# A change to a kernel

A Trainium2 kernel in raw Bass. Each change is traced through the code before it is run; then its result is given, and at the end why.

## The inputs

From the reference program:

~~~python
D_MODEL = 1024
BATCH = 1
SEQ = 256
DEPTH = 1
N_MEM = 256
ATTN_GROUPS = ((128, 1), (512, 4), (2048, 16))
N_GROUPS = len(ATTN_GROUPS)
ATTN_HEADS = 8
HEAD_DIM = 64
ATTN_WIDTH = ATTN_HEADS * HEAD_DIM
Q_BLOCK = 128
CONV_WIDTH = D_MODEL
CONV_K = 3
ATTN_COLS = N_GROUPS * 3 * ATTN_WIDTH
IN_WIDTH = ATTN_COLS + 3 * CONV_WIDTH
N_BRANCHES = 2
MEM_HEADS = 4
MEM_HEAD_DIM = 128
MEM_WIDTH = MEM_HEADS * MEM_HEAD_DIM
N_EXPERTS = 32
TOP_K = 4
D_FF = D_MODEL
SWIGLU_LIMIT = 7.0
SWIGLU_ALPHA = 1.702
MOE_BLOCK = 128
EPS = 1e-6
NEG_INF = -1e30
kernel_name = "hybrid_dilated_attn_shortconv_moe"
_drawn_inputs = setup_inputs
def setup_inputs(seed: int = 0) -> dict:
    key = jax.random.key(seed)
    ks = jax.random.split(key, 26)
    nrm = lambda k, shape, fan_in: jax.random.normal(k, shape, jnp.float32) * (fan_in ** -0.5)
    gain = lambda k, shape: 1.0 + 0.02 * jax.random.normal(k, shape, jnp.float32)
    small = lambda k, shape: 0.01 * jax.random.normal(k, shape, jnp.float32)
    L, D, E = DEPTH, D_MODEL, N_EXPERTS
    return {
        "x": jax.random.normal(ks[0], (BATCH, SEQ, D), jnp.float32),
        "mem": jax.random.normal(ks[1], (BATCH, N_MEM, D), jnp.float32),
        "norm_mix": gain(ks[2], (L, D)),
        "w_in": nrm(ks[3], (L, D, IN_WIDTH), D),
        "conv_w": nrm(ks[4], (L, CONV_K, CONV_WIDTH), CONV_K),
        "w_branch_attn": nrm(ks[5], (L, ATTN_WIDTH, D), ATTN_WIDTH),
        "w_branch_conv": nrm(ks[6], (L, CONV_WIDTH, D), CONV_WIDTH),
        "w_gate": nrm(ks[7], (L, D, N_BRANCHES * D), D),
        "b_gate": small(ks[8], (L, N_BRANCHES * D)),
        "w_out": nrm(ks[9], (L, D, D), D),
        "norm_cross": gain(ks[10], (L, D)),
        "norm_mem": gain(ks[11], (L, D)),
        "w_cq": nrm(ks[12], (L, D, MEM_WIDTH), D),
        "w_ckv": nrm(ks[13], (L, D, 2 * MEM_WIDTH), D),
        "w_co": nrm(ks[14], (L, MEM_WIDTH, D), MEM_WIDTH),
        "norm_moe": gain(ks[15], (L, D)),
        "router_w": nrm(ks[16], (L, D, E), D),
        "router_b": small(ks[17], (L, E)),
        "w_exp_gate": nrm(ks[18], (L, E, D, D_FF), D),
        "b_exp_gate": small(ks[19], (L, E, D_FF)),
        "w_exp_up": nrm(ks[20], (L, E, D, D_FF), D),
        "b_exp_up": small(ks[21], (L, E, D_FF)),
        "w_exp_down": nrm(ks[22], (L, E, D_FF, D), D_FF),
        "b_exp_down": small(ks[23], (L, E, D)),
        "norm_final": gain(ks[24], (D,)),
    }
def setup_inputs(seed=0):
    import zlib
    import numpy as np
    out = dict(_drawn_inputs(seed))
    spreads = {}
    factors = {'b_gate': 3.524,
     'norm_cross': 8.0,
     'norm_mem': 3.294,
     'b_exp_gate': 37.405,
     'b_exp_up': 53.427,
     'b_exp_down': 34.773,
     'norm_final': 8.13,
     'norm_moe': 4.132,
     'router_b': 5.78}
    for name, (base, spread) in spreads.items():
        noise = np.random.default_rng([zlib.crc32(name.encode()), seed]).standard_normal(out[name].shape)
        drawn = base * np.exp(spread * noise) if base else spread * noise
        out[name] = jnp.asarray(drawn.astype(out[name].dtype))
    for name, factor in factors.items():
        out[name] = (out[name] * factor).astype(out[name].dtype)
    return out
~~~

## The kernel

This version passes the check below. Parts that the changes do not touch are left out, as marked.

~~~python
from contextlib import ExitStack
import numpy as np
import concourse.bass as bass
from concourse import mybir
F32 = mybir.dt.float32
I32 = mybir.dt.int32
ALU = mybir.AluOpType
ACT = mybir.ActivationFunctionType
AX_X = mybir.AxisListType.X
P = 128
T, D = 256, 1024
TT = T // P
DC = D // P
GROUPS, HEADS, HD = 3, 8, 64
# ... lines 15 to 17 left out
PAIRS = HEADS // 2
CONV_K = 3
MH, MHD = 4, 128
E, TOPK, FF = 32, 4, 1024
SLOTS = 64
# ... lines 23 to 28 left out
C_IDENT = 0
# ... lines 30 to 32 left out
C_SLOT = C_ONES + P
C_PICK = C_SLOT + 2 * SLOTS
C_SLOPE = C_PICK + 3 * SLOTS
C_ALL = C_SLOPE + HEADS
V_MEM, V_MIX, V_CROSS = 0, DC, 2 * DC
V_BGATE = 3 * DC
V_CONV = V_BGATE + 2 * DC
V_ALL = V_CONV + CONV_K * DC
def constants():
# ... lines 42 to 52 left out
    c[:, C_SLOT:C_SLOT + 2 * SLOTS] = np.tile(np.arange(SLOTS), 2)[None, :]
# ... lines 54 to 57 left out
def build(nc, io):
    ctx = ExitStack()
    with ctx:
        def sb(name, shape, dt=F32):
            return ctx.enter_context(nc.sbuf_tensor(name, shape, dt))
        def sem(name):
            return ctx.enter_context(nc.semaphore(name))
# ... lines 65 to 68 left out
        const = sb("const", [P, C_ALL])
        ident = const[:, C_IDENT:C_IDENT + P]
        h = sb("h", [P, TT, D])
        xT = sb("xT", [P, DC, T])
        ycT = sb("ycT", [P, DC, T])
        memT = ycT
        qk = sb("qk", [P, 2, GROUPS, PAIRS, T])
        v = sb("v", [P, GROUPS, TT, AW])
        gates = sb("gates", [P, 2, DC, T])
        kmT = sb("kmT", [P, MH, T])
        vm = sb("vm", [P, TT, MH * MHD])
# ... lines 80 to 82 left out
        vecs = sb("vecs", [P, V_ALL])
        small = sb("small", [P, 64])
        wr = sb("wr", [P, DC, E])
# ... lines 86 to 92 stand in the diff
                 .rearrange("p (c n) -> p c n", c=DC) for n in range(5)]
        spare = ring[:, 3 * SLOT_N + 5 * DC * 256:6 * SLOT_N]
        stage_q = spare[:, 0:2 * GROUPS * T].rearrange("p (u g t) -> p u g t", u=2, g=GROUPS)
# ... lines 96 to 104 left out
        qcT = flat_v[:, 0:MH * T].rearrange("p (m t) -> p m t", m=MH)
# ... lines 106 to 115 left out
        gate_w = flat_pt[:, 256:256 + TT * E].rearrange("p (a e) -> p a e", a=TT)
# ... lines 117 to 127 left out
        hdnT = region(512).rearrange("p (j s) -> p j s", j=4)
        y_sb = region(512)
        spread = region(2 * P).rearrange("p (a s) -> p a s", a=TT)
        spreadT = region(2 * P).rearrange("p (a t) -> p a t", a=TT)
# ... lines 132 to 137 stand in the diff
        def bank(b, lo=0, n=512):
            return ps[:, b * 512 + lo:b * 512 + lo + n]
        sumsq, var, std, rstd = (small[:, 2 * k:2 * k + 2] for k in range(4))
# ... lines 141 to 144 left out
        cmax, cneg, csum, cinv = (small[:, 22 + 8 * k:30 + 8 * k].rearrange("p (a m) -> p a m", a=TT)
                                  for k in range(4))
# ... lines 147 to 154 stand in the diff
        s_branch = sem("w_branch_loaded")
        s_wout = [sem(f"w_out_loaded{n}") for n in range(2)]
        s_cq, s_co = sem("w_cq_loaded"), sem("w_co_loaded")
        s_slot = [sem(f"expert_part_loaded{n}") for n in range(6)]
        s_bias = [sem(f"bias_loaded{n}") for n in range(2)]
        s_half = sem("first_half_used")
        s_zero = sem("zeros_written")
        s_dve = sem("vector_step")
        s_act = sem("scalar_step")
        s_vecT, s_vecs = sem("vec_turned"), sem("vec_ready")
        s_sq, s_var, s_std, s_nrm, s_trn, s_xT = (sem(n) for n in (
            "sumsq_ready", "var_ready", "std_ready", "normed_ready", "normed_turned", "xT_ready"))
        s_unit, s_evac = sem("projection_ready"), sem("projection_copied")
        s_stage, s_score, s_scread = sem("q_staged"), sem("scores_ready"), sem("scores_read")
        s_nmax, s_prob, s_ptp, s_pt = (sem(n) for n in (
            "max_ready", "prob_ready", "prob_turned", "probT_ready"))
        s_pv, s_ya = sem("attn_out_ready"), sem("ya_ready")
        s_xc, s_conv = sem("xc_used"), sem("conv_done")
        s_yat, s_yaT = sem("ya_turned"), sem("yaT_ready")
        s_mixp, s_mixread, s_mix = sem("branch_ready"), sem("branch_read"), sem("mix_ready")
        s_hp, s_h = sem("h_addend_ready"), sem("h_ready")
# ... lines 176 to 197 stand in the diff
        w_in_q = io["w_in"].rearrange("(c p) (q n) -> q p c n", p=P, n=256)
        w_gate_q = io["w_gate"].rearrange("(c p) (q n) -> q p c n", p=P, n=256)
        CONV0 = GROUPS * 3 * AW
        def cols(s, n=512):
            return slot(s)[:, 0:DC * n].rearrange("p (c n) -> p c n", c=DC)
# ... lines 203 to 205 left out
        def load_expert(sp, e, before=None):
            wg = io["w_exp_gate"][bass.ds(e, 1)].rearrange("e (p c) n -> p (e c) n", c=DC)
            wu = io["w_exp_up"][bass.ds(e, 1)].rearrange("e (p c) n -> p (e c) n", c=DC)
# ... lines 209 to 215 stand in the diff
            for k in range(6):
                sp.wait_ge(*free[k])
# ... lines 218 to 238 stand in the diff
            for n in range(2):
                sp.dma_start(rows(1 + n), io["w_branch_conv"].rearrange("(b c p) n -> b p c n", b=2, p=P)[n])\
                    .then_inc(s_branch, 16)
# ... lines 242 to 253 stand in the diff
                load_expert(sp, e, e)
            sp.wait_ge(s_rounds, 1)
            rounds = sp.value_load(rounds_i[0:1, 0:1], min_val=1, max_val=T // SLOTS)
# ... lines 257 to 260 left out
            for tt in range(TT):
                sp.wait_ge(s_out, tt + 1)
                sp.dma_start(io["out"][tt * P:(tt + 1) * P, :], outp[:, tt, :]).then_inc(s_store, 16)
            sp.wait_ge(s_store, 16 * TT)
        @block.gpsimd
        def _(pool):
            nc.gpsimd.memset(stage_q, 0.0).then_inc(s_zero, 1)
            nc.gpsimd.memset(conv_z[:, :, 0:CONV_K - 1], 0.0).then_inc(s_zero, 1)
# ... lines 269 to 286 stand in the diff
            with pool.If(rounds > 1):
# ... lines 288 to 299 stand in the diff
                for tt in range(TT):
                    pe.wait_ge(s_nrm, TT * k + tt + 1)
                    for c in range(DC):
                        last = nc.tensor.transpose(bank(4 + 2 * tt, c * P, P), normed[:, tt, c * P:(c + 1) * P], ident)
                    last.then_inc(s_trn, 1)
            def project_T(b, w, c0, src):
                for j in range(2):
                    for c in range(DC):
                        last = nc.tensor.matmul(bank(b, j * T, T), w[:, c, c0 + j * P:c0 + (j + 1) * P], src[:, c, :],
                                                start=(c == 0), stop=(c == DC - 1))
                return last
            def project(b, w, tt, src):
                for c in range(DC):
# ... lines 313 to 343 stand in the diff
                                     qk[:, 1, g, bass.ds(i, 1), :], start=True, stop=True)
                for g in range(GROUPS):
                    last = nc.tensor.matmul(bank(4, g * P, P), stage_q[:, u, g, 0:P],
                                            qk[:, 1, g, bass.ds(i, 1), 0:P], start=True, stop=True)
                last.then_inc(s_score, 1)
# ... lines 349 to 354 left out
            def attend(i, u):
                pe.wait_ge(s_pt, 2 * i + u + 1)
                for tt, (b0, kts) in enumerate(((2 * GROUPS, 1), (0, 2))):
                    for g in range(GROUPS):
                        for kt in range(kts):
                            last = nc.tensor.matmul(
                                bank(7, 256 + tt * HD, HD), probT[:, b0 + g * kts + kt, :],
                                v[:, g, kt, bass.ds(2 * HD * i + u * HD, HD)],
                                start=(g == 0 and kt == 0), stop=(g == GROUPS - 1 and kt == kts - 1))
                last.then_inc(s_pv, 1)
# ... lines 365 to 376 stand in the diff
                scores(i, 1)
# ... lines 378 to 384 left out
            pe.wait_ge(s_ya, FREE + HEADS)
            for j in range(4):
                for tt in range(TT):
                    last = nc.tensor.transpose(bank(2, j * T + tt * P, P), ya[:, tt, j * P:(j + 1) * P], ident)
            last.then_inc(s_yat, 1)
# ... lines 390 to 396 stand in the diff
                for c in range(4):
                    nc.tensor.matmul(bank(m % 2, 0, T), rows(0)[:, c, m * P:(m + 1) * P], yaT[:, c, :],
                                     start=(c == 0), stop=(c == 3))
                for c in range(DC):
# ... lines 401 to 417 stand in the diff
                                            start=True, stop=True)
# ... lines 419 to 433 left out
            for tt in range(TT):
                pe.wait_ge(s_co_t, tt + 1)
                for half in range(2):
# ... lines 437 to 440 left out
                    last.then_inc(s_hp, 1)
            pe.wait_ge(s_h, 2 * 2 * TT)
            for tt in range(TT):
# ... lines 444 to 450 stand in the diff
            for tt in range(TT):
                for c in range(DC):
                    last = nc.tensor.matmul(bank(6, tt * E, E), xT[:, c, tt * P:(tt + 1) * P], wr[:, c, :],
# ... lines 454 to 462 left out
            def gather(count):
                pe.wait_ge(s_pick, 2 * count)
                for c in range(DC):
                    for tt in range(TT):
# ... lines 467 to 474 stand in the diff
                for part in range(2):
                    pe.wait_ge(s_slot[k0 + part], 16 * count)
                    for j in range(4):
# ... lines 478 to 492 stand in the diff
                last.then_inc(s_sprt, 1)
                gather(gathers + 1)
                pe.wait_ge(s_hdn, count)
                pe.wait_ge(s_xg, gathers + 1)
                for j in range(4):
                    last = nc.tensor.transpose(bank(6, j * P, P),
                                               hdn.rearrange("p (n j) -> p j n", j=4)[:, j, :], ident)
# ... lines 500 to 506 stand in the diff
                        rs = slice(half * SLOTS, (half + 1) * SLOTS)
# ... lines 508 to 515 stand in the diff
            pe.wait_ge(s_rounds, 1)
            rounds = pe.value_load(rounds_i[0:1, 0:1], min_val=1, max_val=T // SLOTS)
            with pe.If(rounds > 1):
                with pe.Fori(1, rounds) as r:
                    gather((E + 1) * r + 1)
                    with pe.Fori(0, E // 2) as i:
                        for u in range(2):
# ... lines 523 to 531 stand in the diff
            act.dma_start(wr[:, :, :], io["router_w"].rearrange("(p c) e -> p c e", c=DC)).then_inc(s_wr, 16)
            act.dma_start(rb[:, :], io["router_b"].rearrange("(a e) -> a e", a=1).to_broadcast([P, E])).then_inc(s_wr, 16)
            act.dma_start(g_moe[:, :], io["norm_moe"].rearrange("(p c) -> p c", c=DC)).then_inc(s_wr, 16)
            def sumsq_std(k, src):
                for tt in range(TT):
                    nc.scalar.activation(normed[:, tt, :], src(tt), ACT.Square,
                                         accum_out=sumsq[:, tt:tt + 1]).then_inc(s_sq, 1)
                act.wait_ge(s_var, k + 1)
                nc.scalar.activation(std, var, ACT.Sqrt).then_inc(s_std, 1)
            def copy_unit(n, dst, src):
# ... lines 542 to 557 stand in the diff
                        if n < 2:
                            dst = qk[:, n, bass.ds(g, 1), 2 * j:2 * j + 2, :]
# ... lines 560 to 566 stand in the diff
                    nc.scalar.activation(prob[:, cs], prob[:, cs], ACT.Exp, bias=nmax[:, u, tt:tt + 1],
                                         scale=HD ** -0.5, accum_out=psum_[:, u, tt:tt + 1]).then_inc(s_prob, 1)
            def copy_probs(i, u):
# ... lines 570 to 582 stand in the diff
                copy_probs(i, 0)
# ... lines 584 to 586 left out
                for b in range(2):
                    act.wait_ge(s_unit, UNITS_A + 5 * i + 4 + b)
                    for j in range(2):
                        ins = nc.scalar.activation(gates[:, b, bass.ds(2 * i + j, 1), :],
                                                   bank(1 - b, j * T, T).rearrange("p (a t) -> p a t", a=1),
                                                   ACT.Sigmoid, bias=vecs[:, bass.ds(V_BGATE + b * DC + j + 2 * i, 1)])
# ... lines 593 to 602 stand in the diff
                    nc.scalar.activation(pc[:, tt, m, :], bank(2 + 2 * tt, m * T, T), ACT.Exp,
                                         bias=cneg[:, tt, m:m + 1], scale=MHD ** -0.5,
                                         accum_out=csum[:, tt, m:m + 1]).then_inc(s_ce, 1)
            for tt in range(TT):
# ... lines 607 to 609 left out
                act.wait_ge(s_cv, tt + 1)
# ... lines 611 to 620 stand in the diff
                act.wait_ge(s_sprt, FREE + count)
                nc.scalar.copy(spreadT, bank(7, 0, TT * P).rearrange("p (a t) -> p a t", a=TT)).then_inc(s_sprT, 1)
                act.wait_ge(s_ht, count)
                nc.scalar.copy(hdnT, bank(6).rearrange("p (j s) -> p j s", j=4)).then_inc(s_hT, 1)
                act.wait_ge(s_y, count)
                nc.scalar.copy(y_sb, bank(7)).then_inc(s_ysb, 1)
# ... lines 627 to 632 stand in the diff
                with act.Fori(1, rounds) as r:
# ... lines 634 to 641 stand in the diff
            steps = [0]
            def link(ins):
                steps[0] += 1
                ins.then_inc(s_dve, 1)
                dve.wait_ge(s_dve, steps[0])
            def norm(k, src, permuted=False):
                dve.wait_ge(s_sq, TT * (k + 1))
                nc.vector.tensor_scalar(var, sumsq, 1.0 / D, EPS, ALU.mult, ALU.add).then_inc(s_var, 1)
                dve.wait_ge(s_std, k + 1)
                link(nc.vector.reciprocal(rstd, std))
                for tt in range(TT):
                    dst, x = normed[:, tt, :], src(tt)
                    if permuted:
                        dst = dst.rearrange("t (c p) -> t c p", c=DC)
                        x = x.rearrange("t (p c) -> t c p", c=DC)
                    nc.vector.tensor_scalar(dst, x, rstd[:, tt:tt + 1], None, ALU.mult).then_inc(s_nrm, 1)
            def gained(k, dst, gain):
                for tt in range(TT):
                    dve.wait_ge(s_trn, TT * k + tt + 1)
                    nc.vector.tensor_tensor(dst[:, :, tt * P:(tt + 1) * P],
                                            bank(4 + 2 * tt, 0, D).rearrange("p (c t) -> p c t", c=DC),
                                            gain.rearrange("p (c o) -> p c o", o=1).to_broadcast([P, DC, P]),
                                            ALU.mult).then_inc(s_xT, 1)
            dve.nop().then_inc(s_scread, FREE)
            dve.nop().then_inc(s_ya, FREE)
# ... lines 667 to 678 stand in the diff
                        out=prob[:, cs], in0=const[:, C_DIST + cs.start:C_DIST + cs.stop], scalar=slope,
                        in1=bank(b, 0, cs.stop - cs.start), op0=ALU.mult, op1=ALU.add)
                ins.then_inc(s_scread, 1)
                dve.wait_ge(s_scread, FREE + 2 * i + u + 1)
                for tt, cs in ((0, slice(KEYS1, SCORES)), (1, slice(0, KEYS1))):
                    ins = nc.vector.tensor_reduce(rowmax[:, tt:tt + 1], prob[:, cs], AX_X, ALU.max)
                n(ins)
                nc.vector.tensor_scalar(nmax[:, u, :], rowmax, -HD ** -0.5, None, ALU.mult).then_inc(s_nmax, 1)
            def take_out(i, u, n):
# ... lines 688 to 690 left out
                for tt in range(TT):
# ... lines 692 to 697 stand in the diff
                k = [0]
                def n(ins):
                    k[0] += 1
                    ins.then_inc(s_dve, 1)
                    dve.wait_ge(s_dve, base + per * i + k[0])
                soft(i, 0, n)
# ... lines 704 to 710 stand in the diff
                for tap in range(CONV_K):
                    for j in range(2):
# ... lines 713 to 715 left out
                        if tap == 0:
                            ins = nc.vector.tensor_scalar(y, z, w, None, ALU.mult)
                        else:
                            ins = nc.vector.scalar_tensor_tensor(out=y, in0=z, scalar=w,
# ... lines 720 to 726 left out
            for m in range(DC):
                dve.wait_ge(s_mixp, m + 1)
                nc.vector.tensor_tensor(mix_a[:, m % 2, :], bank(m % 2, 0, T), gates[:, 0, m, :], ALU.mult)
                nc.vector.tensor_tensor(mix_b[:, m % 2, :], bank(m % 2, T, T), gates[:, 1, m, :], ALU.mult)\
                    .then_inc(s_mixread, 1)
# ... lines 732 to 737 stand in the diff
                    hh = h[:, tt, half * 512:(half + 1) * 512]
                    nc.vector.tensor_tensor(hh, bank(2 + 2 * half + tt), hh, ALU.add).then_inc(s_h, 1)
# ... lines 740 to 763 left out
            for tt in range(TT):
                ins = nc.vector.tensor_tensor(logit[:, tt, 0:E], bank(6, tt * E, E), rb[:, :], ALU.add)
            link(ins)
            for tt in range(TT):
                ins = nc.vector.max(top8[:, tt, :], logit[:, tt, 0:E])
# ... lines 769 to 771 left out
            for tt in range(TT):
                ins = nc.vector.match_replace(out=logit_r[:, tt, :], in_to_replace=wanted[:, tt, :],
# ... lines 774 to 780 left out
            link(nc.vector.tensor_tensor(gate_w[:, :, :], gate_w[:, :, :], chosen[:, :, :], ALU.mult))
            link(nc.vector.tensor_reduce(topsum, gate_w[:, :, :], AX_X, ALU.add))
# ... lines 783 to 789 stand in the diff
                                                     in1=chosen[:, tt, :], op0=ALU.add, op1=ALU.mult)
            link(ins)
# ... lines 792 to 803 left out
            def spreads(e):
                for tt in range(TT):
                    nc.vector.tensor_scalar(spread[:, tt, :], slots2, place[:, tt, bass.ds(e, 1)],
                                            gate_w[:, tt, bass.ds(e, 1)], ALU.is_equal, ALU.mult).then_inc(s_spr, 1)
            def take_gathered(gathers):
                dve.wait_ge(s_gat, gathers)
# ... lines 810 to 816 stand in the diff
                spreads(e)
                dve.wait_ge(s_gate, count)
                nc.vector.tensor_scalar(act_g, bank(4), LIMIT, None, ALU.min).then_inc(s_g, 1)
                dve.wait_ge(s_sig, count)
# ... lines 821 to 828 stand in the diff
            dve.wait_ge(s_rounds, 1)
# ... lines 830 to 834 left out
            rounds = dve.value_load(rounds_i[0:1, 0:1], min_val=1, max_val=T // SLOTS)
            with dve.If(rounds > 1):
                with dve.Fori(1, rounds) as r:
                    nc.vector.tensor_scalar(place[:, :, :], place[:, :, :], -float(SLOTS), None, ALU.add)\
                        .then_inc(s_route, 1)
                    dve.wait_ge(s_route, r)
# ... lines 841 to 844 left out
                            expert_body(2 * i + u, E * r + 2 * i + u + 1, (E + 1) * r + 2 * i + u + 1)
# ... lines 846 to 853 stand in the diff
                                               in1=g_fin, op0=ALU.mult, op1=ALU.mult).then_inc(s_out, 1)
_IN = ("x", "mem", "norm_mix", "w_in", "conv_w", "w_branch_attn", "w_branch_conv", "w_gate", "b_gate", "w_out",
       "norm_cross", "norm_mem", "w_cq", "w_ckv", "w_co", "norm_moe", "router_w", "router_b",
       "w_exp_gate", "b_exp_gate", "w_exp_up", "b_exp_up", "w_exp_down", "b_exp_down", "norm_final")
def kernel(**inputs):
# ... lines 859 to 861 left out
    arrays, io = {}, {}
# ... lines 863 to 870 left out
    for key, a in arrays.items():
        io[key[3:]] = nc.dram_tensor(key, a.shape, F32, kind="ExternalInput").ap()
    io["out"] = nc.dram_tensor("out_h", (T, D), F32, kind="ExternalOutput").ap()
# ... lines 874 to 876 left out
~~~

## The check

Each version is built for the chip and then run in the instruction-level simulator with its race detector on. The run must end, and the outputs must be finite and agree with the reference within bounds. A version can fail by a data race, a semaphore race, a deadlock, NaN or inf, wrong values, a read of memory that it has not written, or a refusal by the build. The simulator fills memory that was never written with NaN and refuses most reads of bytes that still belong to an earlier tile. The race detector takes semaphore waits and drains, with what follows from them, as order. Queue order serves between TensorE's matmuls and transposes, except in the row-tile case below; on another engine it does not order a compute instruction's write after an earlier compute instruction's read, whatever the distance. It also counts as data races, when nothing orders them, two engines on one PSUM bank and 32-partition quadrant, reads included; two matmuls from different row tiles of one tiling mode into one bank and quadrant; and two Pool instructions in which different Q7 cores both read or both write the same 16 partitions, the cores being counted from each operand's start partition. A wait on an engine's compute instruction covers its earlier compute instructions. Most reads of SBUF or PSUM bytes last written under another tensor's name are refused, padding included.

## Change 1, to the kernel above

~~~diff
--- before.py
+++ after.py
@@ -86,7 +86,7 @@
         rb = sb("rb", [P, E])
         g_moe = sb("g_moe", [P, DC])
         rounds_i = sb("rounds_i", [P, 1], I32)
-        mem_in = gates[:, :, :, :].rearrange("p a c t -> p (a c t)")[:, 0:TT * D].rearrange("p (a d) -> p a d", a=TT)
+        mem_in = v[:, :, :, :].rearrange("p g a n -> p (g a n)")[:, 0:TT * D].rearrange("p (a d) -> p a d", a=TT)
         normed = qk[:, 1, :, :, :].rearrange("p g a t -> p (g a t)")[:, 0:TT * D].rearrange("p (a d) -> p a d", a=TT)
         vec_rows = prob[0:V_ALL, 0:P]
         piece = [ring[:, 3 * SLOT_N + n * DC * 256:3 * SLOT_N + (n + 1) * DC * 256]
@@ -132,6 +132,8 @@
         xg = prob[:, 0:DC * SLOTS].rearrange("p (c s) -> p c s", c=DC)
         pick = prob[:, DC * SLOTS:DC * SLOTS + TT * SLOTS].rearrange("p (a s) -> p a s", a=TT)
         bias = [ycT[:, 4 * u:4 * u + 4, :].rearrange("p c t -> p (c t)") for u in range(2)]
+        b_down = kmT[0:E, :, :].rearrange("p m t -> p (m t)")
+        gate_wT = vm[0:E, 0, 0:TT * P].rearrange("p (a t) -> p a t", a=TT)
         outp = qk[:, 0, :, :, :].rearrange("p g a t -> p (g a t)")[:, 0:TT * D].rearrange("p (a d) -> p a d", a=TT)
         g_fin = flat_v[:, 2 * MH * T:2 * MH * T + D]
         ps = ctx.enter_context(nc.psum_tensor("ps", [P, 8 * 512], F32))
@@ -147,8 +149,8 @@
         topneg, topsum, topinv = (small[:, 54 + 2 * k:56 + 2 * k] for k in range(3))
         most = small[:, 60:61]
         rounds_f = small[:, 61:64]
-        s_const, s_vec, s_x, s_mem, s_wr, s_gfin = (sem(n) for n in (
-            "const_loaded", "vec_loaded", "x_loaded", "mem_loaded", "router_loaded", "final_gain_loaded"))
+        s_ident, s_const, s_vec, s_x, s_mem, s_wr, s_bd, s_gfin = (sem(n) for n in (
+            "ident_loaded", "const_loaded", "vec_loaded", "x_loaded", "mem_loaded", "router_loaded", "down_bias_loaded", "final_gain_loaded"))
         s_ckv = [sem(f"ckv_loaded{n}") for n in range(2)]
         s_in = [sem(f"w_in_loaded{n}") for n in range(3)]
         s_piece = [sem(f"piece_loaded{n}") for n in range(5)]
@@ -176,22 +178,23 @@
         s_cs, s_cm, s_ce, s_cn, s_ct, s_cpt, s_cv, s_co_t = (sem(n) for n in (
             "cross_scores", "cross_max", "cross_exp", "cross_prob", "cross_turned", "cross_probT",
             "cross_out", "cross_outT"))
-        s_seed = sem("sum_seeded")
+        s_seed, s_w, s_wT = sem("sum_seeded"), sem("token_weights_ready"), sem("token_weights_turned")
         s_lg, s_top, s_ex, s_sel, s_pos, s_route = (sem(n) for n in (
             "logits_ready", "top_ready", "top_exp_ready", "chosen_ready", "positions_ready", "routes_ready"))
         s_rounds = sem("rounds_ready")
         s_pick, s_gat, s_xg = sem("pick_ready"), sem("gathered"), sem("xg_ready")
-        s_gate, s_g, s_sig, s_up, s_hdn = (sem(n) for n in (
-            "gate_ready", "gate_clamped", "sigmoid_ready", "up_ready", "hdn_ready"))
+        s_gate, s_g, s_sig, s_up, s_lin, s_hdn = (sem(n) for n in (
+            "gate_ready", "gate_clamped", "sigmoid_ready", "up_ready", "up_clamped", "hdn_ready"))
         s_spr, s_sprt, s_sprT = sem("spread_ready"), sem("spread_turned"), sem("spreadT_ready")
         s_ht, s_hT, s_y, s_ysb, s_sum = (sem(n) for n in (
             "hdn_turned", "hdnT_ready", "y_ready", "y_copied", "sum_updated"))
         s_out = sem("out_ready")
         s_store = sem("out_stored")
         FREE = 1
-        UNITS_0 = 4
-        UNITS_A = UNITS_0 + 6 * GROUPS
+        UNITS_A = 6 * GROUPS
         UNITS_B = UNITS_A + 5 * PAIRS
+        UNITS_M = UNITS_B + 4
+        COPIED_B = 2 + UNITS_A + 4 * PAIRS
         PART_SLOT = (1, 2, 3, 4, 5, 0)
         w_in = io["w_in"].rearrange("(c p) n -> p c n", p=P)
         w_gate = io["w_gate"].rearrange("(c p) n -> p c n", p=P)
@@ -209,7 +212,7 @@
             wd = io["w_exp_down"][bass.ds(e, 1)].rearrange("e (b p j) n -> p b (e j) n", b=2, j=4)
             parts = [wg[:, 0:4, :], wg[:, 4:8, :], wu[:, 0:4, :], wu[:, 4:8, :], wd[:, 0, :, :], wd[:, 1, :, :]]
             if before is None:
-                free = ((s_mixp, DC), (s_mixp, DC), (s_hp, 2), (s_hp, 4), (s_unit, UNITS_B + 2), (s_hp, 4 + 2 * TT))
+                free = ((s_unit, UNITS_B + 2), (s_unit, UNITS_M), (s_hp, 2), (s_hp, 4), (s_unit, UNITS_M + 2), (s_hp, 4 + 2 * TT))
             else:
                 free = ((s_half, 3 * before - 2), (s_gate, before), (s_half, 3 * before - 1), (s_up, before),
                         (s_half, 3 * before), (s_y, before))
@@ -218,21 +221,21 @@
                 sp.dma_start(rows(PART_SLOT[k]), parts[k]).then_inc(s_slot[k], 16)
         @block.sync
         def _(sp):
-            for n in range(2):
-                sp.dma_start(cols(3 + n), io["w_ckv"].rearrange("(c p) n -> p c n", p=P)[:, :, n * 512:(n + 1) * 512])\
-                    .then_inc(s_ckv[n], 16)
+            sp.dma_start(h[:, :, :], io["x"].rearrange("(a p) d -> p a d", p=P)).then_inc(s_x, 16)
             for n in range(3):
                 sp.dma_start(cols(n), w_in[:, :, n * AW:(n + 1) * AW]).then_inc(s_in[n], 16)
+            sp.dma_start(const[:, P:], io["const"][:, P:]).then_inc(s_const, 16)
             def load_pieces(i, units):
                 for n in range(5):
                     src = w_in_q[bass.ds(CONV0 // 256 + 4 * n + i, 1)] if n < 3 else \
                         w_gate_q[bass.ds(4 * (n - 3) + i, 1)]
-                    sp.wait_ge(s_unit, units(n))
+                    if units:
+                        sp.wait_ge(s_unit, units(n))
                     sp.dma_start(piece[n], src.rearrange("q p c n -> p (q c) n")).then_inc(s_piece[n], 16)
-            load_pieces(0, lambda n: UNITS_0)
+            load_pieces(0, None)
             with sp.Fori(1, GROUPS) as g:
                 for n in range(3):
-                    sp.wait_ge(s_unit, UNITS_0 + 6 * g - 4 + 2 * n)
+                    sp.wait_ge(s_unit, 6 * g - 4 + 2 * n)
                     sp.dma_start(cols(n), w_in[:, :, bass.ds(3 * AW * g + n * AW, AW)]).then_inc(s_in[n], 16)
             sp.wait_ge(s_unit, UNITS_A)
             sp.dma_start(rows(0), io["w_branch_attn"].rearrange("(c p) n -> p c n", p=P)).then_inc(s_branch, 16)
@@ -242,12 +245,16 @@
             with sp.Fori(0, PAIRS - 1) as i:
                 load_pieces(i + 1, lambda n: UNITS_A + 5 * i + 1 + n)
             sp.wait_ge(s_unit, UNITS_B)
+            sp.dma_start(mem_in, io["mem"].rearrange("(a p) d -> p a d", p=P)).then_inc(s_mem, 16)
             for n in range(2):
                 sp.dma_start(cols(3 + n), io["w_out"].rearrange("(c p) n -> p c n", p=P)[:, :, n * 512:(n + 1) * 512])\
                     .then_inc(s_wout[n], 16)
             sp.wait_ge(s_conv, FREE + PAIRS)
             sp.dma_start(cols(5), io["w_cq"].rearrange("(c p) n -> p c n", p=P)).then_inc(s_cq, 16)
             sp.wait_ge(s_mixp, DC)
+            for n in range(2):
+                sp.dma_start(cols(1 + n), io["w_ckv"].rearrange("(c p) n -> p c n", p=P)[:, :, n * 512:(n + 1) * 512])\
+                    .then_inc(s_ckv[n], 16)
             sp.dma_start(rows(0), io["w_co"].rearrange("(c p) n -> p c n", p=P)).then_inc(s_co, 16)
             load_expert(sp, 0)
             with sp.Fori(1, E) as e:
@@ -269,18 +276,25 @@
             nc.gpsimd.memset(logit[:, :, E:E + 4], SENTINEL).then_inc(s_zero, 1)
             nc.gpsimd.memset(wanted[:, :, 4:8], SENTINEL).then_inc(s_zero, 1)
             nc.gpsimd.memset(place[:, :, E:E + 2], -1.0).then_inc(s_zero, 1)
-            pool.wait_ge(s_mixp, DC)
+            pool.wait_ge(s_zero, 1)
+            pool.wait_ge(s_evac, 2 + UNITS_A)
+            with pool.Fori(0, PAIRS) as i:
+                for u in range(2):
+                    rs = slice(u * HD, (u + 1) * HD)
+                    pool.wait_ge(s_score, 2 * i + u + 1)
+                    nc.gpsimd.tensor_copy(stage_q[rs, u, :, :], qk[rs, 0, :, bass.ds(i, 1), :]).then_inc(s_stage, 1)
+            pool.wait_ge(s_unit, UNITS_M)
             for u in range(2):
                 nc.gpsimd.memset(bias[u], 0.0).then_inc(s_zero, 1)
             pool.wait_ge(s_zero, 7)
             def load_bias(u, e):
-                for k, name in enumerate(("b_exp_gate", "b_exp_up", "b_exp_down")):
+                for k, name in enumerate(("b_exp_gate", "b_exp_up")):
                     pool.dma_start(bias[u][k:k + 1, :], io[name][bass.ds(e, 1), :]).then_inc(s_bias[u], 16)
             for u in range(2):
                 load_bias(u, u)
             with pool.Fori(1, E // 2) as i:
                 for u in range(2):
-                    pool.wait_ge(s_y, 2 * i + u - 1)
+                    pool.wait_ge(s_up, 2 * i + u - 1)
                     load_bias(u, 2 * i + u)
             pool.wait_ge(s_rounds, 1)
             rounds = pool.value_load(rounds_i[0:1, 0:1], min_val=1, max_val=T // SLOTS)
@@ -288,12 +302,12 @@
                 with pool.Fori(1, rounds) as r:
                     with pool.Fori(0, E // 2) as i:
                         for u in range(2):
-                            pool.wait_ge(s_y, E * r + 2 * i + u - 1)
+                            pool.wait_ge(s_up, E * r + 2 * i + u - 1)
                             load_bias(u, 2 * i + u)
         @block.tensor
         def _(pe):
             def turn_vectors():
-                pe.wait_ge(s_const, 16)
+                pe.wait_ge(s_ident, 16)
                 pe.wait_ge(s_vec, 16 * 5)
                 nc.tensor.transpose(bank(2, 0, V_ALL), vec_rows, ident[0:V_ALL, 0:V_ALL]).then_inc(s_vecT, 1)
             def turn_normed(k):
@@ -313,31 +327,23 @@
                     last = nc.tensor.matmul(bank(b), src[:, c, tt * P:(tt + 1) * P], w[:, c, :],
                                             start=(c == 0), stop=(c == DC - 1))
                 return last
-            pe.nop().then_inc(s_score, FREE)
+            pe.nop().then_inc(s_score, 2)
             pe.nop().then_inc(s_sprt, FREE)
             turn_vectors()
             turn_normed(0)
-            pe.wait_ge(s_ckv[0], 16)
             pe.wait_ge(s_xT, TT)
-            for j in range(2):
-                last = project_T(j, cols(3), j * 256, memT).then_inc(s_unit, 1)
-            pe.wait_ge(s_ckv[1], 16)
-            for tt in range(TT):
-                pe.wait_ge(s_evac, tt + 1)
-                project(tt, cols(4), tt, memT).then_inc(s_unit, 1)
-            turn_normed(1)
-            pe.wait_ge(s_xT, 2 * TT)
             with pe.Fori(0, GROUPS) as g:
                 for n in range(3):
                     pe.wait_ge(s_in[n], 16 * g + 16)
                     for j in range(2):
-                        pe.wait_ge(s_evac, UNITS_0 + 6 * g + 2 * n + j - 1)
+                        pe.wait_ge(s_evac, 6 * g + 2 * n + j + 1)
                         if n < 2:
                             last = project_T(j, cols(n), j * 256, xT)
                         else:
                             last = project(j, cols(n), j, xT)
                         last.then_inc(s_unit, 1)
             def scores(i, u):
+                pe.wait_ge(s_stage, 2 * i + u + 1)
                 pe.wait_ge(s_scread, FREE + 2 * i + u)
                 for g in range(GROUPS):
                     nc.tensor.matmul(ps[:, 2 * 512 + g * T:2 * 512 + (g + 1) * T], stage_q[:, u, g, P:T],
@@ -365,12 +371,11 @@
             def unit(i, n):
                 pe.wait_ge(s_piece[n], 16 * i + 16)
                 if n in (0, 2, 3):
-                    pe.wait_ge(s_evac, UNITS_A + 4 * i + {0: 0, 2: 1, 3: 2}[n])
+                    pe.wait_ge(s_evac, 2 + UNITS_A + 4 * i + {0: 0, 2: 1, 3: 2}[n])
                 if n == 4:
                     pe.wait_ge(s_xc, i + 1)
                 project_T(n % 2, piece[n], 0, xT).then_inc(s_unit, 1)
             with pe.Fori(0, PAIRS) as i:
-                pe.wait_ge(s_stage, 2 * i + 2)
                 scores(i, 0)
                 unit(i, 0)
                 turn_probs(i, 0)
@@ -390,7 +395,7 @@
             pe.wait_ge(s_branch, 16 * 3)
             pe.wait_ge(s_yaT, 1)
             pe.wait_ge(s_conv, FREE + PAIRS)
-            pe.wait_ge(s_evac, UNITS_A + 4 * PAIRS)
+            pe.wait_ge(s_evac, COPIED_B)
             for m in range(DC):
                 if m >= 2:
                     pe.wait_ge(s_mixread, m - 1)
@@ -401,17 +406,30 @@
                     last = nc.tensor.matmul(bank(m % 2, T, T), rows(1 + c // 4)[:, c % 4, m * P:(m + 1) * P],
                                             ycT[:, c, :], start=(c == 0), stop=(c == DC - 1))
                 last.then_inc(s_mixp, 1)
+            turn_normed(1)
             pe.wait_ge(s_mix, DC)
             for half in range(2):
                 pe.wait_ge(s_wout[half], 16)
+                if half:
+                    pe.wait_ge(s_xT, 2 * TT)
                 for tt in range(TT):
                     project(2 + 2 * half + tt, cols(3 + half), tt, mixT).then_inc(s_hp, 1)
+            pe.wait_ge(s_ckv[0], 16)
+            pe.wait_ge(s_xT, 2 * TT)
+            pe.wait_ge(s_mixread, DC)
+            for j in range(2):
+                project_T(j, cols(1), j * 256, memT).then_inc(s_unit, 1)
+            pe.wait_ge(s_ckv[1], 16)
+            for tt in range(TT):
+                pe.wait_ge(s_evac, COPIED_B + tt + 1)
+                project(tt, cols(2), tt, memT).then_inc(s_unit, 1)
             turn_normed(2)
             pe.wait_ge(s_cq, 16)
             pe.wait_ge(s_xT, 3 * TT)
             for j in range(2):
+                pe.wait_ge(s_evac, COPIED_B + 3 + j)
                 project_T(j, cols(5), j * 256, xT).then_inc(s_unit, 1)
-            pe.wait_ge(s_evac, UNITS_A + 4 * PAIRS + 2)
+            pe.wait_ge(s_evac, COPIED_B + 6)
             for tt in range(TT):
                 for m in range(MH):
                     last = nc.tensor.matmul(bank(2 + 2 * tt, m * T, T), qcT[:, m, tt * P:(tt + 1) * P], kmT[:, m, :],
@@ -444,7 +462,6 @@
                 for half in range(2):
                     last = nc.tensor.matmul(bank(2 * tt + half), ident, h[:, tt, half * 512:(half + 1) * 512],
                                             start=True, stop=False, skip_group_check=True)
-            last.then_inc(s_seed, 1)
             turn_normed(3)
             pe.wait_ge(s_xT, 4 * TT)
             pe.wait_ge(s_wr, 48)
@@ -467,8 +484,8 @@
                         last = nc.tensor.matmul(bank(6, c * SLOTS, SLOTS), normed[:, tt, c * P:(c + 1) * P],
                                                 pick[:, tt, :], start=(tt == 0), stop=(tt == TT - 1))
                 last.then_inc(s_gat, 1)
-            def wide(b, k0, u, n, w0, row, count):
-                for half in range(2):
+            def wide(b, k0, u, w0, row, count):
+                for half in range(2 if row is not None else 0):
                     nc.tensor.matmul(bank(b)[half * SLOTS:(half + 1) * SLOTS, :],
                                      const[:, C_PICK + row * SLOTS:C_PICK + (row + 1) * SLOTS],
                                      bias[u][:, half * 512:(half + 1) * 512], start=True, stop=False)
@@ -478,15 +495,16 @@
                         for half in range(2):
                             last = nc.tensor.matmul(bank(b)[half * SLOTS:(half + 1) * SLOTS, :],
                                                     w0(part, j), rows(PART_SLOT[k0 + part])[:, j, half * 512:(half + 1) * 512],
-                                                    start=False, stop=(part == 1 and j == 3))
+                                                    start=(row is None and part == 0 and j == 0),
+                                                    stop=(part == 1 and j == 3))
                     if part == 0:
                         last.then_inc(s_half, 1)
                 return last
             def expert_body(u, count, pairs, gathers):
                 pe.wait_ge(s_xg, gathers)
-                pe.wait_ge(s_bias[u], 48 * pairs)
-                wide(4, 0, u, 512, lambda part, j: xg[:, 4 * part + j, :], 0, count).then_inc(s_gate, 1)
-                wide(5, 2, u, 512, lambda part, j: xg[:, 4 * part + j, :], 1, count).then_inc(s_up, 1)
+                pe.wait_ge(s_bias[u], 32 * pairs)
+                wide(4, 0, u, lambda part, j: xg[:, 4 * part + j, :], 0, count).then_inc(s_gate, 1)
+                wide(5, 2, u, lambda part, j: xg[:, 4 * part + j, :], 1, count).then_inc(s_up, 1)
                 pe.wait_ge(s_spr, 2 * count)
                 for tt in range(TT):
                     last = nc.tensor.transpose(bank(7, tt * P, P), spread[:, tt, :], ident)
@@ -500,7 +518,7 @@
                 last.then_inc(s_ht, 1)
                 pe.wait_ge(s_hT, count)
                 pe.wait_ge(s_sprT, count)
-                wide(7, 4, u, 512, lambda part, j: hdnT[:, j, part * SLOTS:(part + 1) * SLOTS], 2, count).then_inc(s_y, 1)
+                wide(7, 4, u, lambda part, j: hdnT[:, j, part * SLOTS:(part + 1) * SLOTS], None, count).then_inc(s_y, 1)
                 pe.wait_ge(s_ysb, count)
                 for tt in range(TT):
                     for half in range(2):
@@ -508,8 +526,19 @@
                         last = nc.tensor.matmul(bank(2 * tt + half), spreadT[rs, tt, :], y_sb[rs, :],
                                                 start=False, stop=False, skip_group_check=True)
                 last.then_inc(s_sum, 1)
-            pe.wait_ge(s_seed, 1)
             gather(1)
+            pe.wait_ge(s_bd, 16)
+            pe.wait_ge(s_w, 1)
+            for tt in range(TT):
+                last = nc.tensor.transpose(bank(7, 128 + tt * P, P)[0:E, :], gate_w[:, tt, :], ident)
+            last.then_inc(s_seed, 1)
+            pe.wait_ge(s_wT, 1)
+            for tt in range(TT):
+                for half in range(2):
+                    last = nc.tensor.matmul(bank(2 * tt + half), gate_wT[:, tt, :],
+                                            b_down[:, half * 512:(half + 1) * 512],
+                                            start=False, stop=False, skip_group_check=True)
+            last.then_inc(s_seed, 1)
             with pe.Fori(0, E // 2) as i:
                 for u in range(2):
                     expert_body(u, 2 * i + u + 1, i + 1, 2 * i + u + 1)
@@ -523,9 +552,8 @@
                             expert_body(u, E * r + 2 * i + u + 1, E // 2 * r + i + 1, (E + 1) * r + 2 * i + u + 1)
         @block.scalar
         def _(act):
-            act.dma_start(const[:, :], io["const"]).then_inc(s_const, 16)
-            act.dma_start(mem_in, io["mem"].rearrange("(a p) d -> p a d", p=P)).then_inc(s_mem, 16)
-            act.dma_start(h[:, :, :], io["x"].rearrange("(a p) d -> p a d", p=P)).then_inc(s_x, 16)
+            act.nop().then_inc(s_evac, 2)
+            act.dma_start(ident, io["const"][:, 0:P]).then_inc(s_ident, 16)
             for row, name, n in ((V_MEM, "norm_mem", DC), (V_MIX, "norm_mix", DC), (V_CROSS, "norm_cross", DC),
                                  (V_BGATE, "b_gate", 2 * DC), (V_CONV, "conv_w", CONV_K * DC)):
                 act.dma_start(vec_rows[row:row + n, :], io[name].rearrange("(a n) -> a n", n=P)).then_inc(s_vec, 16)
@@ -542,16 +570,9 @@
                 act.wait_ge(s_unit, n)
                 nc.scalar.copy(dst, src).then_inc(s_evac, 1)
             two = "p (a t) -> p a t"
-            act.wait_ge(s_mem, 16)
-            sumsq_std(0, lambda tt: mem_in[:, tt, :])
             act.wait_ge(s_x, 16)
+            sumsq_std(0, lambda tt: h[:, tt, :])
             act.wait_ge(s_trn, TT)
-            sumsq_std(1, lambda tt: h[:, tt, :])
-            for j in range(2):
-                copy_unit(1 + j, kmT[:, 2 * j:2 * j + 2, :], bank(j).rearrange(two, a=2))
-            for tt in range(TT):
-                copy_unit(3 + tt, vm[:, tt, :], bank(tt))
-            act.wait_ge(s_trn, 2 * TT)
             with act.Fori(0, GROUPS) as g:
                 for n in range(3):
                     for j in range(2):
@@ -560,7 +581,7 @@
                             src = bank(j).rearrange("p (g a t) -> p g a t", g=1, a=2)
                         else:
                             dst, src = v[:, bass.ds(g, 1), j, :], bank(j).rearrange("p (g n) -> p g n", g=1)
-                        copy_unit(UNITS_0 + 6 * g + 2 * n + j + 1, dst, src)
+                        copy_unit(6 * g + 2 * n + j + 1, dst, src)
             def exps(i, u):
                 act.wait_ge(s_nmax, 2 * i + u + 1)
                 for tt, cs in ((0, slice(KEYS1, SCORES)), (1, slice(0, KEYS1))):
@@ -570,13 +591,7 @@
                 act.wait_ge(s_ptp, 2 * i + u + 1)
                 nc.scalar.copy(probT[:, :, :], ps[:, 5 * 512:5 * 512 + SCORES].rearrange("p (b q) -> p b q", q=P))\
                     .then_inc(s_pt, 1)
-            act.wait_ge(s_zero, 1)
-            act.wait_ge(s_evac, UNITS_A)
             with act.Fori(0, PAIRS) as i:
-                act.wait_ge(s_score, FREE + 2 * i)
-                for u in range(2):
-                    rs = slice(u * HD, (u + 1) * HD)
-                    nc.scalar.copy(stage_q[rs, u, :, :], qk[rs, 0, :, bass.ds(i, 1), :]).then_inc(s_stage, 1)
                 exps(i, 0)
                 act.wait_ge(s_conv, FREE + i)
                 copy_unit(UNITS_A + 5 * i + 1, gb_sb, bank(0).rearrange(two, a=2))
@@ -593,10 +608,17 @@
                     ins.then_inc(s_evac, 1)
             act.wait_ge(s_yat, 1)
             nc.scalar.copy(yaT, ps[:, 2 * 512:4 * 512].rearrange("p (j t) -> p j t", j=4)).then_inc(s_yaT, 1)
+            act.wait_ge(s_mem, 16)
+            sumsq_std(1, lambda tt: mem_in[:, tt, :])
             act.wait_ge(s_h, 2 * TT)
+            act.wait_ge(s_trn, 2 * TT)
             sumsq_std(2, lambda tt: h[:, tt, :])
             for j in range(2):
-                copy_unit(UNITS_B + 1 + j, qcT[:, 2 * j:2 * j + 2, :], bank(j).rearrange(two, a=2))
+                copy_unit(UNITS_B + 1 + j, kmT[:, 2 * j:2 * j + 2, :], bank(j).rearrange(two, a=2))
+            for tt in range(TT):
+                copy_unit(UNITS_B + 3 + tt, vm[:, tt, :], bank(tt))
+            for j in range(2):
+                copy_unit(UNITS_M + 1 + j, qcT[:, 2 * j:2 * j + 2, :], bank(j).rearrange(two, a=2))
             for tt in range(TT):
                 act.wait_ge(s_cm, tt + 1)
                 for m in range(MH):
@@ -611,10 +633,14 @@
                 nc.scalar.copy(ocT[:, tt, :, :], bank(tt).rearrange("p (m t) -> p m t", m=MH)).then_inc(s_co_t, 1)
             act.wait_ge(s_h, 4 * TT)
             sumsq_std(3, lambda tt: h[:, tt, :])
+            act.dma_start(g_fin, io["norm_final"].rearrange("(a d) -> a d", a=1).to_broadcast([P, D])).then_inc(s_gfin, 16)
+            act.dma_start(b_down, io["b_exp_down"]).then_inc(s_bd, 16)
             act.wait_ge(s_top, 1)
             for tt in range(TT):
                 nc.scalar.activation(gate_w[:, tt, :], logit[:, tt, 0:E], ACT.Exp,
                                      bias=topneg[:, tt:tt + 1]).then_inc(s_ex, 1)
+            act.wait_ge(s_seed, 1)
+            nc.scalar.copy(gate_wT, bank(7, 128, TT * P)[0:E, :].rearrange("p (a t) -> p a t", a=TT)).then_inc(s_wT, 1)
             def expert_body(count):
                 act.wait_ge(s_g, count)
                 nc.scalar.activation(act_s, act_g, ACT.Sigmoid, scale=ALPHA).then_inc(s_sig, 1)
@@ -627,6 +653,7 @@
             with act.Fori(0, E // 2) as i:
                 for u in range(2):
                     expert_body(2 * i + u + 1)
+            act.wait_ge(s_sum, E)
             act.wait_ge(s_rounds, 1)
             rounds = act.value_load(rounds_i[0:1, 0:1], min_val=1, max_val=T // SLOTS)
             with act.If(rounds > 1):
@@ -634,8 +661,7 @@
                     with act.Fori(0, E // 2) as i:
                         for u in range(2):
                             expert_body(E * r + 2 * i + u + 1)
-            act.dma_start(g_fin, io["norm_final"].rearrange("(a d) -> a d", a=1).to_broadcast([P, D])).then_inc(s_gfin, 16)
-            act.wait_ge(s_sum, E * rounds)
+                    act.wait_ge(s_sum, E * r + E)
             sumsq_std(4, lambda tt: bank(2 * tt, 0, D))
         @block.vector
         def _(dve):
@@ -667,12 +693,10 @@
             dve.nop().then_inc(s_conv, FREE)
             dve.wait_ge(s_vecT, 1)
             link(nc.vector.tensor_copy(vecs[:, :], bank(2, 0, V_ALL)))
-            norm(0, lambda tt: mem_in[:, tt, :])
-            gained(0, memT, vecs[:, V_MEM:V_MEM + DC])
-            norm(1, lambda tt: h[:, tt, :])
-            gained(1, xT, vecs[:, V_MIX:V_MIX + DC])
+            norm(0, lambda tt: h[:, tt, :])
+            gained(0, xT, vecs[:, V_MIX:V_MIX + DC])
             def soft(i, u, n):
-                dve.wait_ge(s_score, FREE + 2 * i + u + 1)
+                dve.wait_ge(s_score, 2 + 2 * i + u + 1)
                 slope = const[:, bass.ds(C_SLOPE + u + 2 * i, 1)]
                 for cs, b in ((slice(0, KEYS1), 2), (slice(KEYS1, SCORES), 4)):
                     ins = nc.vector.scalar_tensor_tensor(
@@ -692,6 +716,7 @@
                     ins = nc.vector.tensor_scalar(ya[:, tt, bass.ds(2 * HD * i + u * HD, HD)],
                                                   bank(7, 256 + tt * HD, HD), rinv[:, u, tt:tt + 1], None, ALU.mult)
                 ins.then_inc(s_ya, 1)
+            dve.wait_ge(s_const, 16)
             dve.wait_ge(s_zero, 5)
             base, per = steps[0], 7
             with dve.Fori(0, PAIRS) as i:
@@ -704,7 +729,7 @@
                 soft(i, 1, n)
                 take_out(i, 0, n)
                 dve.wait_ge(s_unit, UNITS_A + 5 * i + 3)
-                dve.wait_ge(s_evac, UNITS_A + 4 * i + 2)
+                dve.wait_ge(s_evac, 2 + UNITS_A + 4 * i + 2)
                 nc.vector.tensor_tensor(conv_z[:, :, CONV_K - 1:], bank(0).rearrange("p (a t) -> p a t", a=2),
                                         gc_sb[:, :, :], ALU.mult).then_inc(s_xc, 1)
                 dve.wait_ge(s_xc, i + 1)
@@ -732,6 +757,9 @@
                 dve.wait_ge(s_mixread, m + 1)
                 nc.vector.tensor_tensor(mixT[:, m, :], mix_a[:, m % 2, :], mix_b[:, m % 2, :], ALU.add)\
                     .then_inc(s_mix, 1)
+                if m == 3:
+                    norm(1, lambda tt: mem_in[:, tt, :])
+            gained(1, memT, vecs[:, V_MEM:V_MEM + DC])
             for half in range(2):
                 for tt in range(TT):
                     dve.wait_ge(s_hp, 2 * half + tt + 1)
@@ -783,7 +811,8 @@
             link(nc.vector.reciprocal(topinv, topsum))
             for tt in range(TT):
                 ins = nc.vector.tensor_scalar(gate_w[:, tt, :], gate_w[:, tt, :], topinv[:, tt:tt + 1], None, ALU.mult)
-            link(ins)
+            ins.then_inc(s_w, 1)
+            dve.wait_ge(s_w, 1)
             dve.wait_ge(s_pos, 1)
             for tt in range(TT):
                 ins = nc.vector.scalar_tensor_tensor(out=place[:, tt, 0:E], in0=bank(7, tt * E, E), scalar=1.0,
@@ -810,7 +839,6 @@
                 nc.vector.tensor_tensor(xg[:, :, :], bank(6).rearrange("p (c s) -> p c s", c=DC),
                                         g_moe[:, :].rearrange("p (c o) -> p c o", o=1).to_broadcast([P, DC, SLOTS]),
                                         ALU.mult).then_inc(s_xg, 1)
-            base_f, per_f = steps[0], 1
             def expert_body(e, count, gathers):
                 picks(e + 1)
                 dve.wait_ge(s_sprt, count)
@@ -821,8 +849,8 @@
                 nc.vector.tensor_tensor(act_s, act_g, act_s, ALU.mult)
                 dve.wait_ge(s_up, count)
                 ins = nc.vector.tensor_scalar(act_l, bank(5), -LIMIT, LIMIT, ALU.max, ALU.min)
-                ins.then_inc(s_dve, 1)
-                dve.wait_ge(s_dve, base_f + count)
+                ins.then_inc(s_lin, 1)
+                dve.wait_ge(s_lin, count)
                 nc.vector.scalar_tensor_tensor(out=hdn, in0=act_l, scalar=1.0, in1=act_s, op0=ALU.add, op1=ALU.mult)\
                     .then_inc(s_hdn, 1)
                 take_gathered(gathers + 1)
@@ -846,8 +874,7 @@
             dve.wait_ge(s_sq, TT * 5)
             nc.vector.tensor_scalar(var, sumsq, 1.0 / D, EPS, ALU.mult, ALU.add).then_inc(s_var, 1)
             dve.wait_ge(s_std, 5)
-            nc.vector.reciprocal(rstd, std).then_inc(s_route, 1)
-            dve.wait_ge(s_route, rounds)
+            link(nc.vector.reciprocal(rstd, std))
             dve.wait_ge(s_gfin, 16)
             for tt in range(TT):
                 nc.vector.scalar_tensor_tensor(out=outp[:, tt, :], in0=bank(2 * tt, 0, D), scalar=rstd[:, tt:tt + 1],
~~~

### Trace

1. The diff, hunk by hunk.
- `mem_in` moves from `gates` to the first `TT * D` = 2048 columns of `v`.
- New views: `b_down` on `kmT[0:E]`, `gate_wT` on `vm[0:E, 0, 0:256]`.
- New semaphores: `s_ident`, `s_bd`, `s_w`, `s_wT`, `s_lin`.
- `UNITS_A` = 18, `UNITS_B` = 38 (`PAIRS` = 4), `UNITS_M` = 42, `COPIED_B` = 2+18+16 = 36.
- Sync: loads `x` first and `const[:, P:]` after the three `w_in` loads; pieces 0 without waits; `mem_in` after `s_unit >= UNITS_B`; `w_ckv` into slots 1, 2 after `s_mixp >= DC`; new `free` waits.
- Pool: takes over the `stage_q` copies; bias loads drop to two rows and wait on `s_up`.
- TensorE: `s_score` preloaded with 2; the memory projections move after the mix; the down bias is seeded through bank 7 and banks 0 to 3.
- ScalarE: `s_evac` preloaded with 2; `ident` loaded alone; `sumsq_std(1)` on `mem_in` after the `yaT` copy; `g_fin`, `b_down` loaded after `sumsq_std(3)`.
- VectorE: `norm(1)` at `m == 3`, `gained(1, memT)` after the mix loop; `s_w`, `s_lin`, final `link`.

2. `s_evac` counts. Group loop, TensorE: `6 * g + 2 * n + j + 1`. First unit needs 1, second 2, both met by the preload; unit (0,1,0) needs 3, the copy of unit 1 out of bank 0. Last unit (2,2,1) needs 18, copy 16, bank 1. After the groups the value is 20; four increments per pair give 36 = `COPIED_B`. Later: `kmT` copies 37, 38; `vm` 39, 40; `qcT` 41, 42. The waits `COPIED_B + tt + 1` (37, 38), `+ 3 + j` (39, 40) and `+ 6` (42) each name the copy that frees the bank. The counts agree.

3. `stage_q` on Pool. Does the copy for pair i overwrite `stage_q[:, u]` while scores read it? Pool waits `s_score >= 2i+u+1`. With preload 2, scores(i,u) raises it to 2i+u+3. i=0 needs 1 and 2; i=1,u=0 needs 3 = scores(0,0); i=3,u=1 needs 8 = scores(2,1). That is the previous reader of the same half. `qk[:, 0]` is covered by `s_evac >= 20`, the zero fill by `pool.wait_ge(s_zero, 1)`. Both operands are SBUF with the same start partition; u=0 and u=1 use partitions 0-63 and 64-127, which are disjoint. Closed by those waits.

4. `load_pieces(0, None)`. The pieces sit in `ring` from `3 * SLOT_N`, which earlier held `w_ckv` in slots 3, 4. That load has moved to slots 1, 2, so nothing precedes the pieces there; `stage_q` lies past them in `spare`.

5. `mem_in` now overlays `v`. `v` is `[P, 3, 2, AW]`; with `ATTN_WIDTH` = 512, columns 0..2047 are groups 0 and 1. The writer is `sp.dma_start(mem_in, ...)`, directly after `sp.wait_ge(s_unit, UNITS_B)`. The readers of `v` are the `attend` matmuls: `v[:, g, kt, bass.ds(2 * HD * i + u * HD, HD)]` for all g. Question: does `s_unit >= 38` cover the last one, attend(3,1)?

6. Value 38 is raised by unit(3,4), the fifth projection of the last pair. A wait on it covers TensorE instructions issued before it only. The lines that place `attend(i, 1)` against `unit(i, 4)` (378 to 384) are left out. The printed dependencies bound what else could order the DMA. Sync's other waits before it are `s_unit` values only (`6 * g - 4 + 2 * n`, `UNITS_A`, then `UNITS_A + 5i + 1 + n`, at most 33 for i=2). No wait on `s_pv` or `s_ya` was added. unit(i,4) waits `s_xc >= i + 1`, which VectorE raises after `soft(i, 1, n)` and `take_out(i, 0, n)`; that reaches attend(i,0), not attend(i,1). The printed VectorE order has no `take_out(i, 1)` before `s_xc`. In the printed TensorE order units are interleaved as filler between attention stages: `scores(i, 0)`, `unit(i, 0)`, `turn_probs(i, 0)`, then `scores(i, 1)`. No printed line puts attend(3,1) ahead of value 38. The write over `v[:, 0:2]` has no printed order after that read, so the suspicion stays open as a write-after-read race.

7. `normed` overlays `qk[:, 1]`. `sumsq_std(1)` writes it after `s_yat >= 1`, which follows every scores matmul on TensorE. Ordered. `norm(1)` at `m == 3` waits `s_sq >= 4`; ScalarE gets there after the `yaT` copy and needs `s_var >= 2`, which VectorE gives in the same call. TensorE's mix needs only `s_mixread` up to 6, reached after `norm(1)`. No cycle forms.

8. `turn_normed(1)` writes banks 4 to 7 (1024 columns from bank 4 and 6). The last readers, the `probT` copy and `take_out`, are covered by `s_pt` and `s_ya >= FREE + HEADS`. `gained(1)` reads banks 4-7; the `w_out` projection for half 1 writes banks 4, 5 and waits `s_xT >= 2 * TT`; half 0 uses banks 2, 3. `gained(1)` writes `memT` = `ycT`, read by the mix matmuls: `s_trn` for k=1 comes after them in TensorE order. That line closes it. `turn_normed(2)` waits `s_nrm`, after the `h` additions that read banks 2-5.

9. `sumsq_std(2)` rewrites `normed` after `s_trn >= 2 * TT` and `s_h >= 4`. `qcT` on `flat_v` is written after VectorE's read of `mem_in`, through `s_h`. Bias zeroing on `ycT` waits `UNITS_M` = 42, the last `memT` reader. Expert parts for slots 1, 2 wait 40 and 42, the last readers of `cols(1)`, `cols(2)`; slot 5 waits 44.

10. Down-bias seed. `b_down` on `kmT` and `g_fin` are issued after `s_h >= 4 * TT`, past cross attention; both are written under their own tensor's name. The transpose into bank 7 columns 128-383 waits `s_w`, while VectorE after `s_w` reads `bank(7, tt * E, E)` for `place`. Same bank and quadrant 0? TensorE first runs `gather(1)`, which waits `s_pick >= 2`; picks depend on `place`, written by that very read. Ordered. The copy to `gate_wT` precedes `s_wT`, which TensorE takes before `expert_body` writes bank 7. The K=32 seed matmuls write banks 0-3 in their own tiling mode, all row tile 0. `wide` with `row` None starts each half in its own quadrants.

11. The final `link` counts `steps[0]`; the expert increments moved to `s_lin`, so `s_dve` stays static provided the pair loop's total is added in left-out lines. `32 * pairs` matches two DMAs of 16.

12. Weighing. Counts, banks and aliases close in steps 2-4 and 7-11. The open item is the `mem_in` DMA over `v`, guarded only by `s_unit >= 38` with no printed wait on `s_pv` or `s_ya`; the chain through `s_xc` reaches only attend(i,0). It is the earliest unclosed access, and the forecast is a data race between that DMA and attend(3,1). A pass would need attend(3,1) issued before unit(3,4).

Verdict before the run: it fails with a data race (chance of passing: 33 in 100).

### Result

The version failed with a data race.

~~~text
RaceCondition: Serialization hazard (Pool instruction with Q7 core 4 writing SBUF partitions 64-79 then Pool instruction with Q7 core 0 writing SBUF partitions 64-79): the earlier instruction is Pool instruction #9 and engine Pool is only synchronized with Pool instructions through #5 when the current instruction issues; two Q7 cores both reading, or both writing, the same 16 SBUF partitions at the same time can corrupt data and hang the Pool engine (seen on trn2 hardware). Make the Pool engine wait for the earlier instruction's completion before it issues the current one.
Earlier instruction:
I-288 :  PL Memset out=[dt.float32@place_set+32:[[68, 128], [34, 2], [1, 2]]] mode=Const constant=3212836864  update:S[zeros_written]++1
Current instruction:
I-311 :  PL TensorCopy out=[dt.float32@ring_set+1596160:[[24576, 64], [1, 768]]] in=[dt.float32@qk_set:R[Pool_tmp_316][[6144, 64], [1024, 3], [1, 256]]]  update:S[q_staged]++1
~~~

## Trying a fix

The message pairs Pool instruction #9, the `place[:, :, E:E + 2]` memset, with a `stage_q` copy. The memset starts at partition 0, so core 4 writes partitions 64-79. The copy writes `stage_q[rs, u, :, :]` with `rs` = 64-127 for u = 1; cores count from partition 64, so core 0 writes 64-79. The change put these copies on Pool behind `pool.wait_ge(s_zero, 1)`, which covers the `stage_q` fill (#5) but not the four later memsets. Waits on `s_evac` and `s_score` do not depend on those memsets. A repair must complete all five before the first copy. Raising this count supplies that once, outside the loop. The later bias memsets already follow the last copy through `s_stage`, TensorE and `s_unit >= UNITS_M`.

~~~diff
--- before.py
+++ after.py
@@ -277,5 +277,5 @@
             nc.gpsimd.memset(wanted[:, :, 4:8], SENTINEL).then_inc(s_zero, 1)
             nc.gpsimd.memset(place[:, :, E:E + 2], -1.0).then_inc(s_zero, 1)
-            pool.wait_ge(s_zero, 1)
+            pool.wait_ge(s_zero, 5)
             pool.wait_ge(s_evac, 2 + UNITS_A)
             with pool.Fori(0, PAIRS) as i:
~~~

Five memsets raise `s_zero` to 5 before this wait and need nothing from the copies, so it cannot deadlock; the two bias memsets still bring it to 7. Copies for u = 0 and u = 1 use disjoint partitions, and each half keeps its core mapping across pairs. The chief risk is a hidden race: the `mem_in` DMA over `v` against `attend(3, 1)`, whose order against `unit(3, 4)` rests on left-out lines. That order is likely safe, so passing is favoured. Chance of passing: 73 in 100.

The patched version passed the check.

The run confirms that waiting for all five memsets removes the reported overlap and that no second fault stops the check; the patched version was not run on a chip. The patch cures the fault and keeps the copies on Pool, giving up only their possible overlap with four memsets. The text before the patch says "Waits on `s_evac` and `s_score` do not depend on those memsets": from pair 1, u = 0, the `s_score` wait does, through TensorE's `s_stage` wait on Pool's first copy, which covers the memsets before it. It also says that all five must complete "before the first copy": the four later memsets need only be complete before the first u = 1 copy, since the u = 0 copies start at partition 0, as the memsets do, and so have the same core on each partition.

## Why change 1 failed

The deciding rule comes from the check: cores are counted from each operand's start partition, and two cores may not both write, or both read, the same 16 partitions unordered, even in different tensors. Queue order on Pool does not supply that order. In the earlier kernel these memsets were safe because ScalarE made the copies. The message reports corruption and hangs on trn2.

The trace in hindsight. The trace reached its outcome by a wrong cause. Step 6 decided it, suspecting the `mem_in` DMA over `v` against attend(3,1), resting on left-out lines. The patched version keeps that DMA and its wait unchanged and passes, so the detector finds it ordered.

Step 3 is false in "Closed by those waits": it compared u=0 with u=1 and never the first u=1 copy with the earlier memsets. Step 12 is false in "the earliest unclosed access": that copy, before scores(0,1), comes earlier.

The counts of steps 2, 3, 6 and 9 recount correctly. Step 2 is wrong only in what `+ 6` is for: the matmuls behind it write banks 2 to 5, while copies 41 and 42 read banks 0 and 1, so that wait makes `qcT` ready and does not free the bank written. Step 11 also rested on left-out lines; the pass settles it.

To carry over. When a compute instruction moves onto Pool, list the other Pool compute instructions that write the partitions it writes, or read the partitions it reads, in any tensor, and count cores from each operand's start partition. Where different cores fall on the same 16 partitions, check that a semaphore wait, direct or through other engines, or an explicit drain orders the two instructions.
